# A change to a kernel

A Trainium2 kernel in raw Bass. Each change is traced through the code before it is run; then its result is given, and at the end why.

## The inputs

From the reference program:

~~~python
D_MODEL = 1024
BATCH = 1
SEQ = 256
DEPTH = 2
GRID_W = 64
CTX_LEN = 256
EPS = 1e-6
F32 = jnp.float32
MLA_HEADS = 4
MLA_Q_RANK = 256
MLA_KV_RANK = 128
MLA_NOPE = 64
MLA_ROPE = 32
MLA_V = 64
MLA_QK = MLA_NOPE + MLA_ROPE
Q_BLOCK = 128
ROPE_BASE = 10000.0
HG_HEADS = 4
HG_DK = 64
HG_DV = 64
ML_HEADS = 4
ML_DK = 64
ML_DV = 64
RT_HEADS = 4
RT_DK = 64
RT_DV = 64
CHUNK = 64
N_BRANCH = 4
BRANCH_W = 256
D_FF = 4 * D_MODEL
IN_SIZES = (
    MLA_Q_RANK, MLA_KV_RANK, MLA_ROPE,
    HG_HEADS * HG_DK, HG_HEADS * HG_DV, HG_HEADS * HG_DK, HG_HEADS * HG_DK, HG_HEADS * HG_DV,
    ML_HEADS * ML_DK, ML_HEADS * ML_DK, ML_HEADS * ML_DV, ML_HEADS * ML_DV, 4 * ML_HEADS,
    RT_HEADS * RT_DK, RT_HEADS * RT_DK, RT_HEADS * RT_DV, RT_HEADS * RT_DV,
    N_BRANCH * D_MODEL,
)
IN_WIDTH = sum(IN_SIZES)
kernel_name = 'hybrid_mla_hgrn2_mlstm_retention_dit'
~~~

The reference program's inputs, by name, type and shape:

~~~text
x: float32 [1, 256, 1024]
c: float32 [1, 1024]
ctx: float32 [1, 256, 1024]
c_ctx: float32 [1024]
w_mod: float32 [2, 1024, 6144]
b_mod: float32 [2, 6144]
norm1_g: float32 [2, 1024]
norm2_g: float32 [2, 1024]
w_in: float32 [2, 1024, 7856]
mla_qa_g: float32 [2, 256]
mla_kva_g: float32 [2, 128]
w_uq: float32 [2, 256, 384]
w_ukv: float32 [2, 128, 512]
mla_qn_g: float32 [2, 96]
mla_kn_g: float32 [2, 96]
hg_lb_raw: float32 [2, 256]
hg_norm_g: float32 [2, 64]
ml_gate_b: float32 [2, 16]
ml_norm_g: float32 [2, 64]
rt_decay_logit: float32 [2, 2, 4]
rt_norm_g: float32 [2, 64]
w_branch: float32 [2, 4, 256, 1024]
w_out: float32 [2, 1024, 1024]
w_ff1: float32 [2, 1024, 4096]
w_ff2: float32 [2, 4096, 1024]
~~~

## The kernel

This version passes the check below. Parts that the changes do not touch are left out, as marked.

~~~python
from contextlib import ExitStack
import concourse.bass as bass
from concourse import mybir
ALU = mybir.AluOpType
ACT = mybir.ActivationFunctionType
F32 = mybir.dt.float32
F32R = mybir.dt.float32r
BF16 = mybir.dt.bfloat16
U16 = mybir.dt.uint16
AX_X = mybir.AxisListType.X
P = 128
D = 1024
KD = D // P
LAT = 256
# ... lines 15 to 42 left out
    def up(self, event):
        self.count += 1
        self.events[event] = self.count
        return self.sem, 1
    def at(self, event):
        return self.sem, self.reached.get(event, 1)
def extra(l, stage, i):
    if l:
        return []
    if stage == "ff":
        return [("mod",) + DOTS[i - 1]] if 0 < i <= len(DOTS) else []
    if stage == "in":
        return [("mod", 0, 12 + IN_EXTRA.index(i))] if i in IN_EXTRA else []
# ... lines 56 to 132 left out
def build(nc, io, reached):
    with ExitStack() as ctx:
# ... lines 135 to 250 left out
        LE = [unit(36 + 3 * d, 3).rearrange("p (s t) -> p s t", s=6) for d in range(2)]
# ... lines 252 to 258 left out
        GP = sb("GP", 256)[:, :].rearrange("p (s g) -> p s g", s=4)
# ... lines 260 to 282 left out
        product = signal("product")
# ... lines 284 to 300 left out
        s_dot = signal("modulation_products")
# ... lines 302 to 315 left out
        s_la = signal("mlstm_scalar")
        s_lv = signal("mlstm_vector")
# ... lines 318 to 346 left out
        def sources(key):
            kind, l = key[0], key[1]
            if kind == "mod" and key[1:] in MIXER_DOTS + DOTS:
                n = (MIXER_DOTS + DOTS).index(key[1:])
                return [(0, 2048, io["w_mod_rows"][:, n * 2048:(n + 1) * 2048])]
            if kind == "mod":
# ... lines 353 to 386 left out
        def read(eng, name):
            eng.wait_ge(*product.at(name))
            return bank_of(name)
        def freed(name, sig, event):
            new_frees[name] = (sig, event)
# ... lines 392 to 399 left out
        def _(pe):
# ... lines 401 to 694 left out
            def hgrn_far(l):
# ... lines 696 to 698 left out
                for s in range(2):
                    for n in range(2):
                        for h, ps in enumerate(outs):
                            d = (h + n + s) % 2
                            if n:
                                pe.wait_ge(*product.at(("far", l, s, h)))
                            last = scores(ps[:, s * 256:(s + 1) * 256], d, h, LAT + s * P, P, query(d, h, 0, LAT), n == 0, n == 1)
                            if n == 0:
                                last.then_inc(*product.up(("far", l, s, h)))
# ... lines 708 to 755 left out
            def mlstm_turn(l):
                for r, src in enumerate((GP, FP)):
# ... lines 758 to 762 left out
            def mlstm_scores(l, h):
                near, far = [slice(64 * x, 64 * x + 64) for x in (h % 2, 1 - h % 2)]
                j = h // 2
                if h == 0:
                    pe.wait_ge(*s_la.at(("swapped", l)))
                pair = [bank(("lqk", l, h, b)) for b in range(2)]
                for i in range(2):
                    s = slice(i * P, (i + 1) * P)
                    for ps, k, q in ((pair[0], LK[near, j, s], LQ[near, j, 0:LAT]), (pair[1], LK2[far, j, s], LQ2[far, j, :])):
# ... lines 772 to 781 left out
            def mlstm(l):
# ... lines 783 to 789 left out
                for h in range(HEADS):
                    for d in range(2):
                        ps = bank(("lM", l, h, d))
                        one = tab("ident")[32 * d:32 * d + 4, 32 * d + h:32 * d + h + 1].broadcast_to([4, P])
                        pe.matmul(ps[:, 0:nt], one, LMAX[32 * d:32 * d + 4, 0:nt],
                                  start=True, stop=True).then_inc(*product.up(("lM", l, h, d)))
# ... lines 796 to 800 left out
            def mlstm_values(l, h):
                for d in range(2):
                    ps = bank(("lo", l, h, d))
                    pe.wait_ge(*s_lv.at(("prob", l, h, d)))
                    for g in range(2 if l == 0 else 1):
                        for i in range(2):
# ... lines 807 to 811 left out
                            for n, (b, s) in enumerate(blocks):
                                last = pe.matmul(o, LE[d][:, b, i * P:(i + 1) * P], LV[:, s, h, :],
                                                 start=(n == 0), stop=(n == len(blocks) - 1))
                    last.then_inc(*product.up(("lo", l, h, d)))
# ... lines 816 to 919 left out
            def mla_weights(l, t):
                s0 = first_key(t)
                for h in range(HEADS):
                    pe.wait_ge(*s_aa.at(("exp", l, t, h)))
# ... lines 924 to 1064 left out
        def _(sp):
            def load(n):
                key = plan[n]
                if n >= SLOTS and blocks_last:
# ... lines 1069 to 1071 left out
                    if before[0] == "mod" and before[1:] in MIXER_DOTS + DOTS:
                        user = s_dot
# ... lines 1074 to 1105 left out
            for n in range(3, len(plan)):
# ... lines 1107 to 1119 left out
                if plan[n] == ("gate", 0, MLA, 3):
                    for b in (18, 19):
                        sp.wait_ge(*s_dot.at(("mod", 0, b - 2)))
# ... lines 1123 to 1145 left out
        def _(act):
            def square(l, w, k):
# ... lines 1148 to 1150 left out
                if l > 0 or w > 0:
                    x = (l if w else l - 1, 0 if w else 1, k)
                    if k == KD - 1:
                        for s in range(n // LAT):
                            a = slice(s * LAT, (s + 1) * LAT)
                            act.wait_ge(*s_x.at(("x", *x) if (s + 1) * LAT == n else ("first", *x)))
                            act.activation(ACC[:, k, a], X[:, k, a], ACT.Square, scale=D ** -0.5)\
# ... lines 1158 to 1160 left out
                act.activation(ACC[:, k, 0:n], X[:, k, 0:n], ACT.Square, scale=D ** -0.5)\
                    .then_inc(*s_sq.up(("sq", l, w, k)))
            def norm(l, w):
# ... lines 1164 to 1178 left out
                for s in range(1 if l == 0 and w == 0 else n // LAT):
# ... lines 1180 to 1183 left out
                    act.activation(r, ps[:, 0:a.stop - a.start], ACT.Ln, bias=tab("eps")).then_inc(*s_sq.up(("ln", l, w, s)))
                    act.wait_ge(*s_sq.at(("ln", l, w, s)))
                    act.activation(r, r, ACT.Exp, scale=-0.5).then_inc(*s_sq.up(("rt", l, w, s)))
# ... lines 1187 to 1191 left out
                for k in range(KD):
                    for s in range(n // LAT):
# ... lines 1194 to 1198 left out
                        last = act.activation(high[:, k, a], raw[:, k, a], ACT.Identity, bias=shift[:, k, s:s + 1])
# ... lines 1200 to 1226 left out
            def part_high(l, part):
# ... lines 1228 to 1230 left out
                if (l, part) == (1, PARTED[1]):
                    act.wait_ge(*s_dot.at(("mod",) + DOTS[-1]))
# ... lines 1233 to 1272 left out
            def merged_high(l, ks):
                nt = T if l == 0 else LAT
                for k in ks:
                    act.wait_ge(*s_ma.at(("acc", l, MLA, k)))
                    act.activation(A_HI[:, k, 0:nt], ACC[:, k, 0:nt], ACT.Copy, scale=0.5).then_inc(*s_mh.up(("a", l, k)))
# ... lines 1278 to 1298 left out
            def evac(l, name, j):
                nt = T if l == 0 else LAT
                key = (name, l, j)
                if name in ("hff", "hfb"):
                    ps = read(act, key)
                    keys, r = (EARLY, FW) if name == "hff" else (LATE, BW)
                    for i in range(2):
                        src = ps[64 * i:64 * i + 64, :]
                        act.activation(keys[r, 2 * j + i, :], src, ACT.Sigmoid, scale=-1.0)
# ... lines 1308 to 1322 left out
                elif name == "mk":
                    ps = read(act, key)
                    last = act.activation(LK[:, j, :], ps[:, :], ACT.Copy, scale=HD ** -0.5)
# ... lines 1326 to 1351 left out
            def branch_features(n, l):
                nt = T if l == 0 else LAT
                for j in range(2):
                    ps = read(act, ("o", n, l, j))
                    act.activation(SQ[:, j, 0:nt], ps[:, 0:nt], ACT.Square, scale=HD ** -0.5)\
# ... lines 1357 to 1359 left out
                for j in range(2):
                    ps = read(act, ("os", n, l, j))
                    freed(("os", n, l, j), "branch_raw", ("oln", n, l, j))
                    act.activation(RS[:, j, 0:nt], ps[:, 0:nt], ACT.Ln, bias=tab("eps")).then_inc(*s_oa.up(("oln", n, l, j)))
                for j in range(2):
                    act.wait_ge(*s_oa.at(("oln", n, l, j)))
                    act.activation(RS[:, j, 0:nt], RS[:, j, 0:nt], ACT.Exp, scale=-0.5).then_inc(*s_oa.up(("ort", n, l, j)))
            def branch_tokens(l):
                rounds = range(2 if l == 0 else 1)
                act.wait_ge(*s_lp.at(("add", l, HEADS - 1)))
                for g in rounds:
                    src = LOT[:, 2 * g:2 * g + 2, :, :].rearrange("p s h f -> p (s h f)")
                    act.activation(SQ[:, g, :], src, ACT.Square).then_inc(*s_oa.up(("osq", ML, l, g)))
                retention_decay(l, 0)
                retention_decay(l, 1)
                act.preload_act_table(ACT.Sqrt)
                for g in rounds:
                    act.wait_ge(*s_ov.at(("sum", ML, l, g)))
                    act.activation(broot[:, g, :], bsum[:, g, :], ACT.Sqrt, bias=tab("eps"), scale=1.0 / HD)\
                        .then_inc(*s_oa.up(("ort", ML, l, g)))
            def gate(l, n, m):
                nt = T if l == 0 else LAT
                ps = read(act, ("gt", l, n, m))
                freed(("gt", l, n, m), "merge_gate", ("sg", l, n, m))
                i = MERGES.index((l, n, m))
                if i >= 3:
                    before = MERGES[i - 3]
                    act.wait_ge(*(s_mv.at(("mp", *before)) if before[1] == HG else s_ma.at(("acc", *before))))
                act.activation(SG[:, i % 3, 0:nt], ps[:, 0:nt], ACT.Tanh, scale=0.5).then_inc(*s_sg.up(("sg", l, n, m)))
            def merge(l, n, ms=range(KD), parts=True, ahead=()):
                for m in ms:
                    gate_first = n == ML and m == 0
                    if m % 2 == 0 and not gate_first and parts:
                        part_high(l, next_part(("gate", n, m // 2)))
                    if m not in ahead:
                        gate(l, n, m)
                    if gate_first:
                        part_high(l, next_part(("gate", n, m // 2)))
                    if n == MLA and m >= 2:
                        merged_high(l, [m - 2])
            def log_sigmoid_parts(a, b, src):
                act.activation(a, src, ACT.Abs).then_inc(*s_la.up(("ls", "abs", act_step[0])))
                act.wait_ge(*s_la.at(("ls", "abs", act_step[0])))
                act.activation(a, a, ACT.Exp, scale=-1.0).then_inc(*s_la.up(("ls", "exp", act_step[0])))
                act.wait_ge(*s_la.at(("ls", "exp", act_step[0])))
                last = act.activation(b, a, ACT.Ln, bias=1.0)
                act_step[0] += 1
                return last
            act_step = [0]
            def mlstm_gates(l):
                act.wait_ge(*s_pv.at(("mg", l, 0)))
                f = gates.rearrange("p s (d x h) -> p s d x h", d=2, x=2)[:, :, :, 1, :]
                act.wait_ge(*s_lv.at(("fcopy", l)))
                log_sigmoid_parts(gtmp, gtmp2, logf).then_inc(*s_la.up(("ln1p", l)))
            def swap_halves(l):
                act.wait_ge(*s_pa.at(("mk", l, 1)))
                for o, i in ((LQ2, LQ[:, :, 0:LAT]), (LK2, LK[:, :, LAT:T])):
                    for x in range(2):
                        a, b = slice(64 * x, 64 * x + 64), slice(64 - 64 * x, P - 64 * x)
                        last = act.activation(o[a], i[b], ACT.Copy)
                last.then_inc(*s_la.up(("swapped", l)))
            def mlstm(l):
                nt = T if l == 0 else LAT
                nb = 6 if l == 0 else 4
                ps = read(act, ("lm", l))
                freed(("lm", l), "mlstm_scalar", ("em", l))
                act.activation(EMT[:, 0:nt // P, :], ps[:, 0:nt // 2].rearrange("p (s g) -> p s g", g=64), ACT.Exp,
# ... lines 1427 to 1435 stand in the diff
                    act.wait_ge(*s_rv.at(("deccopy", l)))
                    log_sigmoid_parts(sm[:, 16 + 8 * l:24 + 8 * l], sm[:, 32 + 8 * l:40 + 8 * l], sm[:, 8 * l:8 * l + 8])\
                        .then_inc(*s_la.up(("rln", l)))
            def retention_decay(l, h):
                if h == 0:
                    act.wait_ge(s_rtab.sem, 16 * (l + 1))
                    act.wait_ge(*s_rv.at(("lgam", l)))
                for d, (far, e) in enumerate(((RADF, RD[h]), (RADB, RDB))):
                    if h and d:
                        act.wait_ge(*s_rp.at(("d", l, h - 1)))
                    act.activation(e, far, ACT.Exp, scale=lgam(l, d, h)).then_inc(*s_ra.up(("e", l, h, d)))
            def mla_keys(l):
                act.wait_ge(*s_og.at(("og", HG, l, 1)))
                ps = read(act, ("kv", l, 0))
                act.activation(AKV, ps[:, :], ACT.Copy).then_inc(*s_aa.up(("kvc", l)))
                freed(("kv", l, 0), "mla_scalar", ("kvsq", l))
                act.activation(SQ[:, 0, :], ps[:, :], ACT.Square).then_inc(*s_aa.up(("kvsq", l)))
            def mla_latents(l):
                nt = T if l == 0 else LAT
                last_round = 1 if l == 0 else 0
                for j in range(2):
                    ps = read(act, ("ql", l, j))
                    act.activation(AQL[:, j, 0:nt], ps[:, 0:nt], ACT.Copy).then_inc(*s_aa.up(("qlc", l, j)))
                    if j:
                        act.wait_ge(*product.at(("ot", ML, l, 0)))
                    freed(("ql", l, j), "mla_scalar", ("qlsq", l, j))
                    act.activation(QL_SQ[j][:, 0:nt], ps[:, 0:nt], ACT.Square).then_inc(*s_aa.up(("qlsq", l, j)))
                act.wait_ge(*s_og.at(("og", ML, l, last_round)))
                merge(l, ML, [0])
                act.preload_act_table(ACT.Sqrt)
                ps = read(act, ("kvs", l))
                freed(("kvs", l), "mla_scalar", ("kvrt", l))
                act.activation(aroot[:, 0:4], ps[:, 0:4], ACT.Sqrt, bias=tab("eps"), scale=1.0 / 128)\
                    .then_inc(*s_aa.up(("kvrt", l)))
                ps = read(act, ("qls", l))
                freed(("qls", l), "mla_scalar", ("qlrt", l))
                act.activation(aroot[:, 4:4 + nt // P], ps[:, 0:nt // P], ACT.Sqrt, bias=tab("eps"), scale=1.0 / 256)\
                    .then_inc(*s_aa.up(("qlrt", l)))
                retention_decay(l, 2)
            def mla_head_norms(l):
                nt = T if l == 0 else LAT
                merge(l, ML, [1])
                for x, bs in enumerate((range(3), (2, 0, 1))):
                    n = nt if x == 0 else T
                    for b in bs:
                        if (x, b) == (1, 2):
                            act.wait_ge(*s_aa.at(("krope", l)))
                            src = KROPE
                        else:
                            act.wait_ge(*s_av.at((("aqc", "akc")[x], l, b)))
                            src = (AQ, AK)[x][:, b, 0:n]
                        act.activation(ASQ[x][b][:, 0:n], src, ACT.Square, scale=QK ** -0.5)\
                            .then_inc(*s_aa.up(("hsq", l, x, b)))
                retention_decay(l, 3)
                merge(l, ML, [2])
                act.preload_act_table_set("natural_log_exp_and_others")
                for x in range(2):
                    n = nt if x == 0 else T
                    ps = read(act, ("ahs", l, x))
                    freed(("ahs", l, x), "mla_scalar", ("hln", l, x))
                    r = ASQ[x][1][:, 0:n]
                    act.activation(r, ps[:, 0:n], ACT.Ln, bias=tab("eps")).then_inc(*s_aa.up(("hln", l, x)))
                    act.wait_ge(*s_aa.at(("hln", l, x)))
                    act.activation(r, r, ACT.Exp, scale=-0.5).then_inc(*s_aa.up(("hrt", l, x)))
                merge(l, ML, [3, 4])
            def mla_exp(l, t):
                g, i = divmod(t, 2)
                w = T - P * first_key(t)
                for h in range(HEADS):
                    act.wait_ge(*s_av.at(("nmax", l, t, h // 2)))
                    ps = bank_of(("as", l, t, h))
                    freed(("as", l, t, h), "mla_scalar", ("exp", l, t, h))
# ... lines 1508 to 1510 left out
                    act.activation(AP_[h][:, 0:w], ps[:, 0:w], ACT.Exp, bias=sm[:, c:c + 1], scale=QK ** -0.5,
                                   accum_out=asum[:, g, 4 * i + h:4 * i + h + 1]).then_inc(*s_aa.up(("exp", l, t, h)))
# ... lines 1513 to 1624 left out
        def _(dve):
            def norm(l, w):
# ... lines 1627 to 1645 left out
                for k in range(KD):
# ... lines 1647 to 1652 left out
                    for s in range(n // LAT):
# ... lines 1654 to 1658 left out
                        last = dve.scalar_tensor_tensor(out=raw[:, k, a], in0=X[:, k, a], scalar=coefv[:, l, w, k, s:s + 1],
                                                        in1=RS[:, 0, a], op0=ALU.mult, op1=ALU.mult)
# ... lines 1661 to 1683 left out
            def part_low(l, part, halves=range(2)):
                i = place[part_key(l, part)]
                raw = ring[:, (i % SLOTS) * SLOT:(i % SLOTS + 1) * SLOT]
                hi, lo = high_of(part), low_of(l, part)
                a, b = IN_COLS[part[1]] if part[0] == "in" else (0, 256)
                h = KD * (b - a) // 2
                for x in halves:
                    c = slice(h * x, h * (x + 1))
                    dve.wait_ge(*s_mh.at(("w", l, part, x)))
                    dve.tensor_tensor(lo[:, c], raw[:, c], hi[:, c], ALU.subtract).then_inc(*s_ml.up(("w", l, part, x)))
# ... lines 1694 to 1711 left out
            def merged_low(l, ks):
                nt = T if l == 0 else LAT
                for k in ks:
                    dve.wait_ge(*s_mh.at(("a", l, k)))
                    dve.scalar_tensor_tensor(out=A_LO[:, k, 0:nt], in0=ACC[:, k, 0:nt], scalar=0.5, in1=A_HI[:, k, 0:nt],
                                             op0=ALU.mult, op1=ALU.subtract)\
                        .then_inc(*s_ml.up(("a", l, k)))
            def split_low(l, f):
                i = place[ff_block(l, f)]
                raw = ring[:, (i % SLOTS) * SLOT:(i % SLOTS + 1) * SLOT]
                hi, lo = ff_parts(l, f)
                for x in range(2):
                    a = slice(1024 * x, 1024 * (x + 1))
                    dve.wait_ge(*s_whi.at((l, f, x)))
                    dve.tensor_tensor(lo[:, a], raw[:, a], hi[:, a], ALU.subtract).then_inc(*s_wlo.up((l, f, x)))
# ... lines 1727 to 1733 left out
            def first_modulation(i):
# ... lines 1735 to 1742 left out
                dve.scalar_tensor_tensor(out=coefv[:, 0, 0, k], in0=modv[:, 0, 8 + 2 * i:10 + 2 * i, :], scalar=1.0,
                                         in1=prm(0, "g1")[:, k].unsqueeze(2).broadcast_to([P, 2, 2]),
                                         op0=ALU.add, op1=ALU.mult).then_inc(*s_mod.up(("coef", 0, 0, i)))
                dve.wait_ge(*s_mod.at(("coef", 0, 0, i)))
            def mixer_dot(b):
# ... lines 1748 to 1758 left out
                else:
                    w = weights(dve, ("mod", 0, b))[:, 0:2048]
                w = w.rearrange("p (j k) -> p j k", j=2)
                for j in range(2):
                    if b > MIXER_DOTS[0][1] or j:
                        dve.wait_ge(*s_dot.at(("scratch", 0, b, 0) if j else ("scratch", 0, b - 1, 1)))
                    dve.scalar_tensor_tensor(out=scratch, in0=w[:, j, :], scalar=1.0, in1=rows[:, 0, :],
                                             op0=ALU.mult, op1=ALU.mult, accum_out=modv[:, 0, 2 * b + j, 0:1])\
                        .then_inc(*s_dot.up(("scratch", 0, b, j)))
                    last = dve.scalar_tensor_tensor(out=w[:, j, :], in0=w[:, j, :], scalar=1.0, in1=rows[:, 1, :],
                                                    op0=ALU.mult, op1=ALU.mult, accum_out=modv[:, 0, 2 * b + j, 1:2])
                last.then_inc(*s_dot.up(("mod", 0, b)))
                new_last["mod", 0, b] = ("mod", 0, b)
                if (0, b) in SUMS:
                    dot_sums(*SUMS[0, b])
            def dot(key):
# ... lines 1775 to 1779 left out
                for j in range(2):
                    for s in range(sides):
                        if s + 1 < sides and (l, b, j) != DOTS[0] + (0,):
                            dve.wait_ge(*s_dot.at(("scratch", l, b, 0) if j else
                                                  ("scratch",) + DOTS[DOTS.index((l, b)) - 1] + (1,)))
                        last = dve.scalar_tensor_tensor(out=w[:, j, :] if s + 1 == sides else dotted,
                                                        in0=w[:, j, :], scalar=1.0, in1=crow[:, s, :],
                                                        op0=ALU.mult, op1=ALU.mult,
                                                        accum_out=modv[:, l, 2 * b + j, s:s + 1])
                        if s + 1 < sides:
                            last.then_inc(*s_dot.up(("scratch", l, b, j)))
                last.then_inc(*s_dot.up(key))
# ... lines 1792 to 1794 left out
            def dot_sums(l, b, n):
                sides = dot_sides(l, b)
                dve.wait_ge(*s_dot.at(("mod", l, b + n - 1)))
# ... lines 1798 to 1802 left out
                for w, scale in ((0, 4), (1, 16)):
                    if (l or w) and b <= scale < b + n:
                        dve.scalar_tensor_tensor(out=coefv[:, l, w, :, 0:sides],
                                                 in0=modv[:, l, 24 * w + 8:24 * w + 16, 0:sides], scalar=1.0,
                                                 in1=prm(l, ("g1", "g2")[w]).unsqueeze(2).broadcast_to([P, KD, sides]),
                                                 op0=ALU.add, op1=ALU.mult).then_inc(*s_mod.up(("coef", l, w)))
# ... lines 1809 to 1833 left out
            def hgrn_gates(l, name, keys, r):
                oml, lb = lbt[:, 8 + 4 * l:12 + 4 * l], lbt[:, 4:8]
                for j in range(2):
                    dve.wait_ge(*s_pa.at((name, l, j)))
                    for h in (2 * j, 2 * j + 1):
                        dve.tensor_scalar(keys[r, h, :], keys[r, h, :], oml[r, h:h + 1], None, ALU.mult)
                        last = dve.tensor_scalar(FT[r, h, :], FT[r, h, :], oml[r, h:h + 1], lb[r, h:h + 1], ALU.mult, ALU.add)
                last.then_inc(*s_hd.up((("kf", "kf0")[name == "hff"], l)))
            def hgrn_place(l, L):
                if L == 0:
                    if l == 0:
                        dve.wait_ge(s_masks.sem, 16)
                    for c in range(4 if l == 0 else 2):
                        ps = read(dve, ("hl", l, 0, c))
                        freed(("hl", l, 0, c), "hgrn_probs", ("self", l, c))
                        dve.tensor_tensor(PT[l][:, :, c, :], ps[:, :].rearrange("p (h t) -> p h t", h=HEADS),
                                          tab("ident").unsqueeze(1).broadcast_to([P, 4, P]), ALU.mult)\
# ... lines 1851 to 1871 left out
            def hgrn_decay0(l):
# ... lines 1873 to 1877 left out
                for queries, r, side in ((LATE, FW, "late"), (EARLY, BW, "early")):
                    q = queries[r, :, 0:nt]
                    dve.tensor_tensor(q, q, FT[r, :, 0:nt], ALU.mult).then_inc(*s_hd.up((side, l, 1)))
            def scale(tile, rows, t0, t1, L):
# ... lines 1882 to 1888 left out
                return dve.tensor_tensor(v, v, f, ALU.mult)
            def gate_product(l, L):
# ... lines 1891 to 1894 left out
                dve.tensor_tensor(F_AT[2 * L], f[:, :, :, 0], f[:, :, :, 1], ALU.mult).then_inc(*s_hd.up(("gate", l, 2 * L)))
            def decay(l, L):
# ... lines 1897 to 1900 left out
                for tile, side in ((LATE, "late"), (EARLY, "early")):
                    dve.wait_ge(*s_hd.at((side, l, L)))
                    rows = slice(0, P) if l == 0 or L < 128 else FW if tile is LATE else BW
                    scale(tile, rows, 0, T if l == 0 else LAT, L).then_inc(*s_hd.up((side, l, 2 * L) if l == 0 or L < 128 else
                                                                                   ("lat" + side, l, 2 * L)))
            def context_decay(l, L):
                for tile, side, rows in ((LATE, "late", BW), (EARLY, "early", FW)):
                    if L > 1:
                        dve.wait_ge(*s_hd.at(("ctx" + side, l, L)))
                    scale(tile, rows, LAT, T, L).then_inc(*s_hd.up(("ctx" + side if L < 128 else side, l, 2 * L)))
            def branch_features(n, l):
# ... lines 1912 to 1914 left out
                for j in range(2):
                    dve.wait_ge(*s_oa.at(("ort", n, l, j)))
                    freed(("o", n, l, j), "branch_normed", ("on", n, l, j))
                    dve.scalar_tensor_tensor(out=RS[:, j, 0:nt], in0=bank_of(("o", n, l, j))[:, 0:nt], scalar=gain,
                                             in1=RS[:, j, 0:nt], op0=ALU.mult, op1=ALU.mult)\
# ... lines 1920 to 1922 left out
                for j in range(2):
                    dve.wait_ge(*s_ov.at(("on", n, l, j)))
                    dve.wait_ge(*s_pa.at((name, l, 1)))
                    dve.tensor_tensor(OUT[:, n % 2, j, 0:nt], RS[:, j, 0:nt], gate[:, j, 0:nt], ALU.mult)\
# ... lines 1927 to 1929 left out
            def branch_tokens(l):
# ... lines 1931 to 1935 left out
                for g in rounds:
# ... lines 1937 to 1941 left out
                    dve.tensor_tensor(RS[:, g, :].rearrange("p (x f) -> p x f", f=HD),
                                      src.rearrange("p (x f) -> p x f", f=HD),
                                      r.unsqueeze(2).broadcast_to([P, 8, HD]), ALU.mult)\
                        .then_inc(*s_ov.up(("on", ML, l, g)))
                part_low(l, ("gate", ML, 0))
                for g in rounds:
# ... lines 1948 to 1951 left out
                    for j in range(2):
                        last = dve.scalar_tensor_tensor(out=OUT[:, ML % 2, j, a], in0=ps[:, j * 256:(j + 1) * 256],
                                                        scalar=prm(l, "mln"), in1=LO[:, j, a], op0=ALU.mult, op1=ALU.mult)
                    last.then_inc(*s_og.up(("og", ML, l, g)))
            def merge(l, n, ms=range(KD), parts=True):
                nt = T if l == 0 else LAT
                for m in ms:
                    if m % 2 == 0 and parts:
                        part_low(l, next_part(("gate", n, m // 2)))
                    dve.wait_ge(*s_sg.at(("sg", l, n, m)))
                    ps = read(dve, ("br", l, n, m))
                    freed(("br", l, n, m), "merge_product", ("mp", l, n, m))
                    g = SG[:, MERGES.index((l, n, m)) % 3, 0:nt]
                    dve.scalar_tensor_tensor(out=ACC[:, m, 0:nt] if n == HG else g, in0=g, scalar=1.0, in1=ps[:, 0:nt],
                                             op0=ALU.add, op1=ALU.mult)\
                        .then_inc(*s_mv.up(("mp", l, n, m)))
                    if n == MLA and m >= 2:
                        merged_low(l, [m - 2])
            def mlstm_gates(l):
                g = gates.rearrange("p s (d x h) -> p s d x h", d=2, x=2)
                dve.wait_ge(*s_pv.at(("mg", l, 0)))
                if l:
                    dve.wait_ge(*product.at(("lT", l - 1, 1)))
                dve.tensor_copy(logf, g[:, :, :, 1, :]).then_inc(*s_lv.up(("fcopy", l)))
                dve.wait_ge(*s_la.at(("ln1p", l)))
                dve.wait_ge(*s_lv.at(("fcopy", l)))
                dve.scalar_tensor_tensor(out=logf.rearrange("p s d h -> p (s d h)"),
                                         in0=logf.rearrange("p s d h -> p (s d h)"), scalar=0.0,
                                         in1=gtmp2.rearrange("p s d h -> p (s d h)"), op0=ALU.min, op1=ALU.subtract)\
                    .then_inc(*s_lv.up(("logf", l)))
                for d, seq in ((0, (2, 3, 0, 1)), (1, (3, 2, 1, 0))):
                    dve.wait_ge(*s_lv.at(("logf", l)))
                    last = dve.tensor_copy(lbefore[:, seq[1], d, :], logf[:, seq[0], d, :])
                    for i in (1, 2):
                        last.then_inc(*s_lv.up(("before", l, d, i)))
                        dve.wait_ge(*s_lv.at(("before", l, d, i)))
                        last = dve.tensor_tensor(lbefore[:, seq[i + 1], d, :], lbefore[:, seq[i], d, :],
                                                 logf[:, seq[i], d, :], ALU.add)
                    last.then_inc(*s_lv.up(("before", l, d, 3)))
            def mlstm_columns(l):
                g = gates.rearrange("p s (d x h) -> p s d x h", d=2, x=2)
                ps = read(dve, ("lF", l))
                freed(("lF", l), "mlstm_vector", ("cols", l, 0))
                f = ps[:, 0:32].rearrange("p (s d h) -> p s d h", s=4, d=2)
                fp = FP.rearrange("p s (d x) -> p s d x", d=2)[:, :, :, 0:HEADS]
                gp = GP.rearrange("p s (d x) -> p s d x", d=2)[:, :, :, 0:HEADS]
                dve.tensor_copy(fp, f).then_inc(*s_lv.up(("cols", l, 1)))
                dve.tensor_tensor(gp, g[:, :, :, 0, :], f, ALU.subtract).then_inc(*s_lv.up(("cols", l, 0)))
            def mlstm_rows(l):
                rows = slice(0, 64)
                ps = read(dve, ("lT", l, 0))
                freed(("lT", l, 0), "mlstm_vector", ("grow", l))
                dve.tensor_copy(LROWS, ps[rows, :]).then_inc(*s_lv.up(("grow", l)))
                dve.wait_ge(*s_lv.at(("grow", l)))
                dve.memset(LMAX, 0.0).then_inc(*s_lv.up(("mz", l)))
                dve.wait_ge(*s_lv.at(("mz", l)))
                b, f0 = LROWS[32:36, ::-1], LROWS[0:4, :]
                dve.tensor_tensor_scan(LMAX[32:36, ::-1], b, b, 0.0, ALU.max, ALU.max)
                dve.tensor_tensor_scan(LMAX[0:4, LAT:T], f0[:, LAT:T], f0[:, LAT:T], 0.0, ALU.max, ALU.max)\
                    .then_inc(*s_lv.up(("mc", l)))
                dve.wait_ge(*s_lv.at(("mc", l)))
                dve.tensor_tensor_scan(LMAX[0:4, 0:LAT], f0[:, 0:LAT], f0[:, 0:LAT], LMAX[0:4, T - 1:T],
                                       ALU.max, ALU.max).then_inc(*s_lv.up(("ml", l)))
                dve.wait_ge(*s_lv.at(("ml", l)))
                ps = read(dve, ("lT", l, 1))
                freed(("lT", l, 1), "mlstm_vector", ("rows", l))
                dve.tensor_tensor(LSUM, ps[rows, :], LMAX, ALU.add).then_inc(*s_lv.up(("rows", l)))
            def mlstm(l):
                nt = T if l == 0 else LAT
                nb = 6 if l == 0 else 4
# ... lines 2022 to 2031 stand in the diff
                        last.then_inc(*s_lv.up(("dist", l, h, d)))
                    if h:
                        mlstm_out(l, h - 1)
                    for d in range(2):
                        dve.wait_ge(*s_lp.at(("mask", l, h, d)))
# ... lines 2037 to 2043 stand in the diff
                mlstm_out(l, HEADS - 1)
            def mlstm_out(l, h):
                n = 4 if l == 0 else 2
                for d in range(2):
                    ps = read(dve, ("lo", l, h, d))
                    freed(("lo", l, h, d), "mlstm_vector", ("out", l, h, d))
                    o = ps[:, 0:n * 65].rearrange("p (s f) -> p s f", f=65)
                    den, em = o[:, :, HD], EMT[:, 0:n, 32 * d + h]
                    t = lden[:, 4 * d:4 * d + n]
                    dve.wait_ge(*s_la.at(("em", l)))
                    dve.tensor_tensor(t, den, em, ALU.max).then_inc(*s_lv.up(("max", l, h, d)))
                    dve.wait_ge(*s_lv.at(("max", l, h, d)))
                    dve.scalar_tensor_tensor(out=t, in0=den, scalar=-1.0, in1=t, op0=ALU.mult, op1=ALU.max)\
                        .then_inc(*s_lv.up(("den", l, h, d)))
                    dve.wait_ge(*s_lv.at(("den", l, h, d)))
                    dve.reciprocal(t, t).then_inc(*s_lv.up(("rcp", l, h, d)))
                    dve.wait_ge(*s_lv.at(("rcp", l, h, d)))
                    if d == 0:
                        out = LOT[:, 0:n, h, :]
                    else:
                        if h >= 2:
                            dve.wait_ge(*s_lp.at(("add", l, h - 2)))
                        out = LTMP[:, h % 2, 0:n * HD].rearrange("p (s f) -> p s f", f=HD)
                    dve.tensor_tensor(out, o[:, :, 0:HD], t.unsqueeze(2).broadcast_to([P, n, HD]), ALU.mult)\
                        .then_inc(*s_lv.up(("out", l, h, d)))
            def lower_bounds():
                dve.tensor_tensor(lbt[:, 0:4], prm(1, "lb"), prm(0, "lb"), ALU.subtract).then_inc(*s_mod.up("lbdiff"))
                for l in range(DEPTH):
                    dve.tensor_copy(sm[:, 8 * l:8 * l + 8], prm(l, "dec")).then_inc(*s_rv.up(("deccopy", l)))
            def retention_decays():
                for l in range(DEPTH):
                    dve.wait_ge(*s_la.at(("rln", l)))
                    dve.scalar_tensor_tensor(out=sm[:, 8 * l:8 * l + 8], in0=sm[:, 8 * l:8 * l + 8], scalar=0.0,
                                             in1=sm[:, 32 + 8 * l:40 + 8 * l], op0=ALU.min, op1=ALU.subtract)\
                        .then_inc(*s_rv.up(("lgam", l)))
            def retention_turn(l):
                for x, src in enumerate((RQ, RK)):
                    ps = read(dve, ("rr", l, x))
                    freed(("rr", l, x), "retention_vector", ("sin", l, x))
                    dve.wait_ge(s_rtab.sem, 16 * (l + 1))
                    tmp = unit(20).rearrange("p (j t) -> p j t", j=2)
                    v = src[:, :, 0:LAT]
                    dve.tensor_tensor(tmp, ps[:, :].rearrange("p (j t) -> p j t", j=2),
                                      RSIN.unsqueeze(1).broadcast_to([P, 2, LAT]), ALU.mult).then_inc(*s_rv.up(("sin", l, x)))
                    dve.tensor_tensor(v, v, RCOS.unsqueeze(1).broadcast_to([P, 2, LAT]), ALU.mult)\
                        .then_inc(*s_rv.up(("cos", l, x)))
                    dve.wait_ge(*s_rv.at(("cos", l, x)))
                    dve.tensor_tensor(v, v, tmp, ALU.add).then_inc(*s_rv.up(("rot", l, x)))
                    dve.wait_ge(*s_rv.at(("rot", l, x)))
            def retention_probs(l, j):
                for b in range(3 if l == 0 else 2):
                    for h in (2 * j, 2 * j + 1):
                        if b == 0:
                            dve.wait_ge(*s_rp.at(("d", l, h)))
                        ps = read(dve, ("rqk", l, h, b))
                        freed(("rqk", l, h, b), "retention_vector", ("prob", l, h, b))
                        dve.scalar_tensor_tensor(out=RPTS[h][b], in0=ps[:, :], scalar=HD ** -0.5,
                                                 in1=RD[h][:, 512 * (b % 2):512 * (b % 2) + 512],
                                                 op0=ALU.mult, op1=ALU.mult).then_inc(*s_rv.up(("prob", l, h, b)))
            def retention(l):
                merge(l, ML, [5])
# ... lines 2105 to 2109 left out
            def mla_latents(l):
# ... lines 2111 to 2118 left out
                for j in range(2):
                    last = dve.scalar_tensor_tensor(out=AQL[:, j, 0:nt], in0=AQL[:, j, 0:nt], scalar=prm(l, "qa")[:, j:j + 1],
                                                    in1=ps[:, 0:nt], op0=ALU.mult, op1=ALU.mult)
# ... lines 2122 to 2124 left out
                dve.scalar_tensor_tensor(out=AKV, in0=AKV, scalar=prm(l, "kva"), in1=ps[:, :],
                                         op0=ALU.mult, op1=ALU.mult).then_inc(*s_av.up(("kvn", l)))
# ... lines 2127 to 2139 left out
            def mla_head_norms(l):
# ... lines 2141 to 2152 left out
                for x in range(2):
                    n = nt if x == 0 else T
                    dve.wait_ge(*s_aa.at(("hrt", l, x)))
                    for b in (2, 0, 1):
                        src = KROPE if (x, b) == (1, 2) else (AQ, AK)[x][:, b, 0:n]
                        dve.scalar_tensor_tensor(out=(AQ, AK)[x][:, b, 0:n], in0=src,
                                                 scalar=prm(l, ("qn", "kn")[x])[:, b:b + 1], in1=ASQ[x][1][:, 0:n],
                                                 op0=ALU.mult, op1=ALU.mult).then_inc(*s_av.up(("hn", l, x, b)))
                merge(l, ML, [3, 4])
            def mla_turn(l):
# ... lines 2163 to 2166 left out
                dve.tensor_tensor(tmp, ps[:, :].rearrange("p (x t) -> p x t", x=2),
                                  ASIN.unsqueeze(1).broadcast_to([P, 2, LAT]), ALU.mult).then_inc(*s_av.up(("sin", l)))
                dve.tensor_tensor(AROPE, AROPE, ACOS.unsqueeze(1).broadcast_to([P, 2, LAT]), ALU.mult)\
# ... lines 2170 to 2172 left out
            def mla_max(l, t, pair):
# ... lines 2174 to 2180 left out
                dve.tensor_scalar(sm[:, c + 8:c + 10], sm[:, c:c + 2], -(QK ** -0.5), None, ALU.mult)\
                    .then_inc(*s_av.up(("nmax", l, t, pair)))
            def residual(l, product_key, event):
# ... lines 2184 to 2188 left out
                for s in range(nt // LAT):
# ... lines 2190 to 2192 left out
                    last = dve.scalar_tensor_tensor(out=X[:, m, a], in0=ps[:, a],
                                                    scalar=modv[:, l, 16 + 24 * w + m, s:s + 1], in1=x[:, m, a],
                                                    op0=ALU.mult, op1=ALU.add)
# ... lines 2196 to 2198 left out
            dve.memset(GP, 0.0)
# ... lines 2200 to 2204 left out
            for l in range(DEPTH):
# ... lines 2206 to 2213 left out
                if l == 0:
                    dve.wait_ge(*s_sil.at("lb"))
                    dve.tensor_scalar(lbt[:, 8:12], zero4, -1.0, 1.0, ALU.mult, ALU.add)
                    dve.tensor_scalar(lbt[:, 12:16], lbt[:, 4:8], -1.0, 1.0, ALU.mult, ALU.add).then_inc(*s_mod.up("oml"))
# ... lines 2218 to 2229 left out
                if l == 0:
                    dve.wait_ge(*s_dot.at(("mod", 0, 11)))
# ... lines 2232 to 2285 left out
                for t, (before, after) in enumerate(RT_FILL[l]):
# ... lines 2287 to 2289 left out
                    if t == last_tile:
                        dve.wait_ge(*s_aa.at(("exp", l, t, HEADS - 1)))
# ... lines 2292 to 2297 left out
                for j in range(2):
# ... lines 2299 to 2301 left out
                    dve.tensor_tensor(OUT[:, MLA % 2, j, 0:nt], PS[ROTATING + j][:, 0:nt], RS[:, j, 0:nt], ALU.mult)\
                        .then_inc(*s_og.up(("og", MLA, l, j)))
                out_low(MLA, l)
                for m in range(KD):
                    merge(l, MLA, [m], parts=l > 0 or m > 0)
                    if l == 0 and m in (3, 4, 5):
                        mixer_dot({3: 16, 4: 17, 5: 18}[m])
                merged_low(l, [KD - 2, KD - 1])
                for m in range(KD):
                    if m in (0, 2, 4):
                        part_low(l, ("out", 1 + m // 2))
                    if m == 0:
                        dve.wait_ge(s_xr.sem, 16 * (l + 1))
                    if m == KD - 1:
                        sum_square(l, 1, m - 1)
                    residual(l, ("wo", l, m), ("x", l, 0, m))
                    if 1 < m < KD - 1:
                        sum_square(l, 1, m - 1)
                    if l == 0 and m == 0:
                        mixer_dot(19)
                    if m == 4:
                        split_low(l, 0)
                    if m == KD - 1:
                        split_low(l, 1)
                norm(l, 1)
                split_low(l, 2)
                for f in range(FF_STEPS):
                    kind, _, b, *half = ff_block(l, f)
                    if kind == "ff1":
                        hidden(l, 2 * b)
                    for key in extra(l, "ff", f - 1) if f else []:
                        dot(key)
                    if 0 < f and f + 2 < FF_STEPS:
                        split_low(l, f + 2)
                    if kind == "ff1":
                        hidden(l, 2 * b + 1)
                    else:
                        if f == FF_STEPS - 1 and l + 1 < DEPTH:
                            part_low(l + 1, ("in", "hff"))
                            part_low(l + 1, ("in", "hfb"))
                        if half[0]:
                            dve.wait_ge(*s_x.at(("half", l, 1, b)))
                        if half[0] and b == KD - 1 and l + 1 < DEPTH:
                            sum_square(l + 1, 0, b - 1)
                        residual(l, ("f2", l, b, half[0]), (("half", "x")[half[0]], l, 1, b))
                        if half[0] and 1 < b < KD - 1 and l + 1 < DEPTH:
                            sum_square(l + 1, 0, b - 1)
        @block.gpsimd
        def _(pool):
            def merge(l, n, ms=range(KD)):
                nt = T if l == 0 else LAT
                for m in ms:
                    pool.wait_ge(*s_mv.at(("mp", l, n, m)))
                    before = MERGES[MERGES.index((l, n, m)) - KD]
                    if before[1] != HG:
                        pool.wait_ge(*s_ma.at(("acc", *before)))
                    pool.tensor_tensor(ACC[:, m, 0:nt], ACC[:, m, 0:nt], SG[:, MERGES.index((l, n, m)) % 3, 0:nt], ALU.add)\
                        .then_inc(*s_ma.up(("acc", l, n, m)))
            def hidden(l, m):
                nt = T if l == 0 else LAT
                r = RS[:, m % 2, 0:nt]
                pool.wait_ge(*s_f1.at(("relu", l, m)))
                if m >= 3:
                    pool.wait_ge(*s_f2.at(("hid", l, m - 3)))
                pool.tensor_tensor(SG[:, m % 3, 0:nt], r, r, ALU.mult).then_inc(*s_fp.up(("sq", l, m)))
# ... lines 2367 to 2377 stand in the diff
                        add(l, h - 1)
                add(l, HEADS - 1)
            def add(l, h):
                n = 4 if l == 0 else 2
                pool.wait_ge(*s_lv.at(("out", l, h, 1)))
                o = LOT[:, 0:n, h, :]
                pool.tensor_tensor(o, o, LTMP[:, h % 2, 0:n * HD].rearrange("p (s f) -> p s f", f=HD), ALU.add)\
                    .then_inc(*s_lp.up(("add", l, h)))
            def retention_decay(l, h):
                for d, e in enumerate((RD[h], RDB)):
                    pool.wait_ge(*s_ra.at(("e", l, h, d)))
                    pool.tensor_tensor(e[:, 0:512], e[:, 0:512], tabb(("mf", "mb")[d]), ALU.mult)\
                        .then_inc(*s_rp.up(("dm", l, h, d)))
                pool.wait_ge(*s_rp.at(("dm", l, h, 1)))
                pool.tensor_tensor(RD[h], RD[h], RDB, ALU.add).then_inc(*s_rp.up(("d", l, h)))
            pool.wait_ge(s_masks.sem, 16)
            for l in range(DEPTH):
                mlstm(l)
                retention_decay(l, 0)
                retention_decay(l, 1)
                merge(l, ML, [0])
                retention_decay(l, 2)
                merge(l, ML, [1])
                retention_decay(l, 3)
                merge(l, ML, range(2, KD))
                merge(l, RT)
                merge(l, MLA)
                for m in range(32):
                    hidden(l, m)
        new = {name: s.events for name, s in signals.items()}
        new["block_last"], new["frees"], new["banks"] = new_last, new_frees, new_banks
        return new
def tables():
    import numpy as np
    f = np.float32
    p = np.arange(P)
    t = np.arange(LAT)
    tf = np.zeros((P, NTF), f)
    def put(name, value):
        tf[:value.shape[0], TF[name][0]:TF[name][1]] = value
    put("ident", np.eye(P, dtype=f))
    put("ones", np.ones((P, P), f))
    put("upto", (p[:, None] <= p[None]).astype(f))
    put("from", (p[:, None] >= p[None]).astype(f))
    put("eps", np.full((P, 1), EPS, f))
    put("sel16", (p[:, None] % 16 == np.arange(16)[None]).astype(f))
    put("sel", (p[:, None] % 32 == np.arange(32)[None]).astype(f))
    def turn(m, start, half):
        for i in range(half):
            m[start + half + i, start + i] = -1
            m[start + i, start + half + i] = 1
    rotm, rotr = np.zeros((P, P), f), np.zeros((P, P), f)
    for start in range(0, P, 16):
        turn(rotm, start, 8)
    for start in (0, 64):
        turn(rotr, start, 32)
    put("rotm", rotm)
    put("rotr", rotr)
    inv = (10000.0 ** (-np.arange(0, 16, 2, dtype=f) / 16)).astype(f)
    ang = [((t // 64).astype(f)[None] * inv[:, None]), ((t % 64).astype(f)[None] * inv[:, None])]
    tm = np.zeros((P, 2 * LAT), f)
    for h in range(HEADS):
# ... lines 2440 to 2446 left out
    far = np.abs(t[None, None] - s).astype(f).reshape(P, 512)
    fwd = (LAT + t[None, None] - s).astype(f).reshape(P, 512)
    bwd = (LAT - t[None, None] + s).astype(f).reshape(P, 512)
    tr = np.concatenate([far, fwd, far, bwd, np.cos(a).astype(f), np.sin(a).astype(f)], 1)
# ... lines 2451 to 2536 left out
~~~

## The check

Each version is built for the chip and then run in the instruction-level simulator with its race detector on. The run must end, and the outputs must be finite and agree with the reference within bounds. A version can fail by a data race, a semaphore race, a deadlock, NaN or inf, wrong values, a read of memory that it has not written, or a refusal by the build. The simulator fills memory that was never written with NaN and refuses most reads of bytes that still belong to an earlier tile.

## Change 1, to the kernel above

~~~diff
--- before.py
+++ after.py
@@ -1427,9 +1427,20 @@
                                scale=-1.0).then_inc(*s_la.up(("em", l)))
                 for h in range(HEADS):
                     for d in range(2):
+                        ps = read(act, ("lM", l, h, d))
+                        if l + h + d == 0:
+                            act.wait_ge(*s_dot.at(("mod", 0, 15)))
+                        if h:
+                            act.wait_ge(*product.at(("lo", l, h - 1, d)))
+                        for s in (2, 3):
+                            last = act.activation(LE[d][:, s, :], ps[:, 0:LAT], ACT.Exp,
+                                                  bias=GP[:, s, 32 * d + h:32 * d + h + 1], scale=-1.0)
+                        last.then_inc(*s_la.up(("far", l, h, d)))
+                        freed(("lM", l, h, d), "mlstm_scalar", ("exp", l, h, d, 0))
                         act.wait_ge(*s_lv.at(("dist", l, h, d)))
-                        act.activation(LE[d][:, 0:nb, :], LE[d][:, 0:nb, :], ACT.Exp, scale=-1.0)\
-                            .then_inc(*s_la.up(("exp", l, h, d)))
+                        for b in ((0, 4) if l == 0 else (0,)):
+                            e = LE[d][:, b:b + 2, :]
+                            act.activation(e, e, ACT.Exp, scale=-1.0).then_inc(*s_la.up(("exp", l, h, d, b)))
                     merge(l, HG, HG_FILL[h])
             def retention_decays():
                 for l in range(DEPTH):
@@ -2022,10 +2033,9 @@
                 for h in range(HEADS):
                     for d in range(2):
                         ps = read(dve, ("lM", l, h, d))
-                        freed(("lM", l, h, d), "mlstm_vector", ("dist", l, h, d))
                         if h:
                             dve.wait_ge(*product.at(("lo", l, h - 1, d)))
-                        for b in range(nb):
+                        for b in ((0, 1, 4, 5) if l == 0 else (0, 1)):
                             s, q0 = (b, 0) if b < 4 else (b - 2, LAT)
                             last = dve.tensor_scalar(LE[d][:, b, :], ps[:, q0:q0 + LAT],
                                                      GP[:, s, 32 * d + h:32 * d + h + 1], 0.0, ALU.subtract, ALU.max)
@@ -2037,7 +2047,12 @@
                         for b in range(nb // 2):
                             ps = read(dve, ("lqk", l, h, b))
                             e = LE[d][:, 2 * b:2 * b + 2, :]
-                            last = dve.tensor_tensor(e, ps[:, :].rearrange("p (s t) -> p s t", s=2), e, ALU.mult)
+                            qk = ps[:, :].rearrange("p (s t) -> p s t", s=2)
+                            if b == 1:
+                                dve.wait_ge(*s_la.at(("far", l, h, d)))
+                                last = dve.scalar_tensor_tensor(out=e, in0=e, scalar=1.0, in1=qk, op0=ALU.min, op1=ALU.mult)
+                            else:
+                                last = dve.tensor_tensor(e, qk, e, ALU.mult)
                             freed(("lqk", l, h, b), "mlstm_vector", ("prob", l, h, 1))
                         last.then_inc(*s_lv.up(("prob", l, h, d)))
                     merge(l, HG, HG_FILL[h])
@@ -2367,11 +2382,11 @@
             def mlstm(l):
                 for h in range(HEADS):
                     for d in range(2):
-                        pool.wait_ge(*s_la.at(("exp", l, h, d)))
                         m = tabb(("mf", "mb")[d]).rearrange("p (s t) -> p s t", s=2)
                         parts = (0, 4) if l == 0 else (0,)
                         for b in parts:
                             e = LE[d][:, b:b + 2, :]
+                            pool.wait_ge(*s_la.at(("exp", l, h, d, b)))
                             last = pool.tensor_tensor(e, e, m, ALU.mult)
                         last.then_inc(*s_lp.up(("mask", l, h, d)))
                     if h:
~~~

### Trace

1. The hunks, in order.
- ScalarE `mlstm`: a new read of PSUM bank `("lM", l, h, d)`, waits on `s_dot` and `product`, two `Exp` activations into `LE[d][:, 2:4, :]` with bias from `GP`, a new event `far`, the free of `lM` tied to `("exp", l, h, d, 0)`, and the in-place `Exp` split into blocks `0:2` and `4:6`.
- VectorE `mlstm`, distances: `freed(("lM", ...))` goes; the loop covers blocks 0, 1, 4, 5 (layer 1: 0, 1).
- VectorE `mlstm`, products: `b == 1` waits on `far` and uses `scalar_tensor_tensor` with `min`, then `mult`.
- GpSimd `mlstm`: the one wait becomes one per part, on `("exp", l, h, d, b)`.

2. The arithmetic. The old blocks 2 and 3 held `exp(-max(M - G, 0))`, with `M = ps[:, 0:LAT]` because `q0 = 0` for `b < 4`, and `G` from `GP[:, s, ...]` with `s = b`. The new activation gives `exp(-1.0 * M + G)` and VectorE takes `min(e, 1.0)`, which is the same function. Can the unclamped exponent overflow? For `d = 0` the latent scan starts from `LMAX[0:4, T - 1:T]`, the maximum over all context columns; for `d = 1` the reversed scan passes columns `LAT:T` before `0:LAT`. If column block `s` of `LROWS` is `GP[:, s]` turned, as `mlstm_turn` suggests (its body is left out), then `G - M <= 0` up to rounding and no inf arises.

3. Operands. The activation has a PSUM input of 256 columns, a `[128, 1]` SBUF bias and an SBUF output of 256 columns. The `scalar_tensor_tensor` has one PSUM tensor input (`qk`), one SBUF input from partition 0 and shapes `[128, 2, 256]` on both. All are within the engines' rules. No buffer is added.

4. Who writes `GP` before ScalarE reads it? VectorE writes it under `("cols", l, 0)`. TensorE reads `GP` in `mlstm_turn`, VectorE turns that into `LMAX`, and the `lM` matmul reads `LMAX`; ScalarE waits on `product.at(("lM", l, h, d))`. The chain closes provided TensorE's waits on `cols` and on `LMAX` stand in the lines left out, which the passing version needed for the same reads.

5. `LE[d][:, 2:4]`. Trip `h = 0`: the new ScalarE write has `("mod", 0, 15)` for `l + h + d == 0`; what else lives in units 36 to 41 is left out and is not judged. Trips `h = 1..3`: the earlier readers are the `lo` matmuls of head `h - 1`, which follow `("prob", l, h - 1, d)`, and `act.wait_ge(*product.at(("lo", l, h - 1, d)))` closes that. The VectorE read waits on `far`, carried by the `s = 3` activation; ScalarE's queue is strict FIFO and the semaphore counts in program order. Blocks `0:2` and `4:6` keep the chain `dist`, `exp`, `mask`, `prob`; for `l = 0` GpSimd waits on `b = 0`, then `b = 4`, and for `l = 1` only `b = 0` is raised and awaited.

6. Freeing `lM`. The event `("exp", l, h, d, 0)` comes after ScalarE's own reads in its queue and after `act.wait_ge(*s_lv.at(("dist", l, h, d)))`, which VectorE raises on its last read of the bank. Both readers are done before TensorE may overwrite it, so the removed `freed` is covered.

7. Two readers of one bank. Trip `l = 0, h = 0, d = 0`. ScalarE: `read(act, ("lM", 0, 0, 0))`, the wait on `("mod", 0, 15)`, then two activations on `ps[:, 0:LAT]`, all 128 partitions. VectorE: `read(dve, ("lM", 0, 0, 0))`, then four `tensor_scalar` on `ps[:, 0:256]` (blocks 0, 1) and `ps[:, 256:512]` (blocks 4, 5), all 128 partitions. `read` is `eng.wait_ge(*product.at(name))` and `return bank_of(name)`, so both get the same bank, released by the same matmul increment.

8. Does anything order the two? ScalarE's wait on `dist` stands after its two activations, so it does not hold them behind VectorE. VectorE's wait on `far` stands in the products loop, after `dist` and after `mask`, so it does not hold the distance reads behind ScalarE. The `s_dot` event is raised by VectorE in `mixer_dot` or `dot`; if raised before the distance loop it says nothing of the reads, and it cannot be raised after `prob` of this head, which needs ScalarE to go on. It is absent for `d = 1` in any case. The one printed line before the VectorE loop that is cut (2022 onward is in the diff, which shows `nt`, `nb`, the loops) adds no wait on `s_la`.

9. Middle and last trips. For `h = 1, d = 0` both engines wait on `("lM", l, 1, 0)` and on `("lo", l, 0, 0)`. VectorE has seen `("mask", l, 0, 1)`, which follows ScalarE's `exp` of head 0 only, and ScalarE has seen no event of VectorE's head 1. Neither covers the other's reads of head 1's bank. Both are released by the same `lo` increment, so real overlap is likely. Trip `l = 1, h = 3, d = 1` is alike, with both engines on `ps[:, 0:256]`. All 16 trips have the unordered pair.

10. Is read against read harmless here? The Trainium skill, page "PSUM — Partial Sum Buffer", states that two different engines on one bank and quadrant at once raise a collision error, ScalarE read with VectorE read included, whether or not the columns are the same, and that colliding readers mostly get wrong data. This is raw Bass, so only the written semaphores keep engines apart. The pair of steps 7 to 9 is a PSUM bank conflict.

11. Deadlock. The `lM` banks are now freed later, at `exp`. `exp(h, d)` needs `dist(h, d)`, `lM(h, d)` and `lo(h - 1, d)`; the old `dist(h, d)` already needed the last two. `lo(h - 1, d)` needs `prob(h - 1, d)`, hence ScalarE's steps of head `h - 1`, which precede in its queue with `merge(l, HG, HG_FILL[h - 1])` between, as before. TensorE's order of bank requests is left out; the printed lines show no cycle. The wait on `("mod", 0, 15)` closes only if VectorE raises it before its `mlstm`, and that call is not printed.

12. Semaphores. `s_la` is raised by ScalarE alone in the printed lines, and the counts come from `up`, so the added events shift the values consistently.

13. Weighing. Values, operands and the SBUF orderings close. The unordered ScalarE and VectorE reads of each `lM` bank are missing an edge on every schedule and are met at `l = 0, h = 0`. The aliasing of `LE` and the place of `("mod", 0, 15)` are unseen and rank lower. A pass would need the detector to let read against read on a bank go by. The forecast is a PSUM bank conflict reported as a race.

Verdict before the run: it fails with a data race (chance of passing: 25 in 100).

### Result

The version failed with a data race.

~~~text
PsumBankConflict: PSUM bank conflict (core 0): DVE READ(ps5) and the earlier Activation READ(ps5) both use PSUM bank 5, partitions 0-31, and nothing orders them: the earlier instruction is Activation instruction #145 and engine DVE is only synchronized with Activation instructions through #142.
Prior Instruction I-10773 : ACT Activation out=[dt.float32@arena_set+19200:[[23040, 128], [1, 256]]] in=[dt.float32@ps5_set:[[512, 128], [1, 256]], dt.float32@GP_set+192:[[256, 128], [1, 1]], -1, 0] func=ActivationFunctionType.Exp  update:S[mlstm_scalar]++1
Current Instruction I-12921 : DVE TensorScalarPtr wait:S[product]>=133 out=[dt.float32@arena_set+18432:[[23040, 128], [1, 256]]] in=[dt.float32@ps5_set:[[512, 128], [1, 256]], dt.float32@GP_set:[[256, 128], [1, 1]], 0] op0=AluOpType.subtract reverse0=False op1=AluOpType.max reverse1=False apply_transpose=False is_tensor_scalar_addr=False is_scalar_tensor_tensor=False is_tensor_tensor_scan=False negate_second_output=False 
~~~

## Trying a fix

Steps 7 and 8 found this: Activation #145 is the `far` read with `GP` offset 192 (`s = 3`, `h = 0`, `d = 0`), TensorScalarPtr is block 0's distance, both on ps5; VectorE's knowledge stops at #142. ScalarE must await `dist` first, since VectorE already awaits `far` later.

~~~diff
--- before.py
+++ after.py
@@ -1433,4 +1433,5 @@
                         if h:
                             act.wait_ge(*product.at(("lo", l, h - 1, d)))
+                        act.wait_ge(*s_lv.at(("dist", l, h, d)))
                         for s in (2, 3):
                             last = act.activation(LE[d][:, s, :], ps[:, 0:LAT], ACT.Exp,
@@ -1438,5 +1439,4 @@
                         last.then_inc(*s_la.up(("far", l, h, d)))
                         freed(("lM", l, h, d), "mlstm_scalar", ("exp", l, h, d, 0))
-                        act.wait_ge(*s_lv.at(("dist", l, h, d)))
                         for b in ((0, 4) if l == 0 else (0,)):
                             e = LE[d][:, b:b + 2, :]
~~~

`dist` rides on VectorE's last read of the bank, so each ScalarE read now follows it in all 16 trips, and the free at `exp` still follows both. No cycle arises: the distance loop awaits no `s_la` event of its own head, and `far` is awaited only in the products. No count or buffer changes. What remains is a second fault hidden by the first, such as an unseen user of `LE` or a wrong value from the unclamped exponent. Chance of passing: 86 in 100.

The patched version passed the check.

The pass confirms that `dist` before the two reads orders the engines on the bank; the patched version was not run on a chip. The patch cures the fault and keeps the whole change. It gives up the overlap of ScalarE's reads with VectorE's distance reads. The word "must" in the try is too strong: a wait on `far` before VectorE's distance loop is another place for the edge, which was not run. ScalarE's `lo` wait, now implied by `dist`, stays.

## Why change 1 failed

The rule comes from the Trainium skill, page "PSUM — Partial Sum Buffer": two engines on one bank and quadrant at once raise a collision error, reads against reads included, and colliding readers mostly get wrong data. A run on a chip would meet the fault whenever the reads overlap. Before the change VectorE was the bank's only printed reader, and `freed` at `dist` held the bank until its last read.

The trace in hindsight. The forecast was right. Steps 7, 8 and 10 decided it. One remark in step 8 is false: no line before the VectorE loop is cut, and the lines that set `nt` and `nb` stand in the printed kernel, not in the diff. Its conclusion, that no wait on `s_la` stands there, holds.

Steps 2, 4 and 11 rested on left-out lines, and step 5 left the aliasing of `LE` open. The patched version keeps the arithmetic of step 2, and the pass bears it out in the simulator. It also keeps the free of step 6 at `exp` and the wait on `("mod", 0, 15)`, and it ran to the end, so neither closes a cycle there. The `GP` bias read of step 4 stands there behind the wait on `dist`, which by itself follows VectorE's writes of `GP`, and the `LE` writes of step 5 follow the same wait, so that run does not test the chains of those steps without it. The doubt of step 13 is settled: the detector reports read against read. The failing order past the conflict, with the rest of the 16 trips of step 9: not shown by these runs.

To carry over. When a raw Bass change puts a second engine on the same PSUM bank and 32-partition quadrant, even if only to read, check that semaphore waits put one engine's accesses after the other's; a shared wait on the producing matmul does not order them.
